# A change to a kernel

A Trainium2 kernel in raw Bass. Each change is traced through the code before it is run; then its result is given, and at the end why.

## The inputs

From the reference program:

~~~python
D_MODEL = 1024
BATCH = 1
SEQ = 1024
DEPTH = 2
DEC_BATCH = 8
DEC_SEQ = 8
PAST_LEN = 8192
PAGE_SIZE = 128
N_EVEN = (DEPTH + 1) // 2
N_ODD = DEPTH // 2
RET_HEADS = 4
RET_DK = D_MODEL // 16
RET_DV = D_MODEL // 8
RET_KEY = RET_HEADS * RET_DK
RET_VALUE = RET_HEADS * RET_DV
RET_CHUNK = 128
ROPE_BASE = 10000.0
LRU_WIDTH = D_MODEL // 2
LRU_BLOCKS = 8
LRU_BLOCK = LRU_WIDTH // LRU_BLOCKS
CONV_W = 4
LRU_C = 8.0
GLA_HEADS = 4
GLA_KEY = D_MODEL // 2
GLA_VALUE = D_MODEL
GLA_DK = GLA_KEY // GLA_HEADS
GLA_DV = GLA_VALUE // GLA_HEADS
GLA_RANK = 16
GLA_TAU = 16.0
GLA_CHUNK = 64
D_FF = 4 * D_MODEL
EPS = 1e-6
EVEN_IN = 2 * RET_KEY + 2 * RET_VALUE + 2 * LRU_WIDTH
EVEN_SPLITS = (RET_KEY, 2 * RET_KEY, 2 * RET_KEY + RET_VALUE, 2 * RET_KEY + 2 * RET_VALUE,
               2 * RET_KEY + 2 * RET_VALUE + LRU_WIDTH)
EVEN_MIX = RET_VALUE + LRU_WIDTH
ODD_IN = 2 * GLA_KEY + 2 * GLA_VALUE + GLA_RANK
kernel_name = 'hybrid_retention_rglru_gla_decode_step'
~~~

The reference program's inputs, by name, type and shape:

~~~text
x_prompt: float32 [1, 1024, 1024]
x_sample: float32 [8, 8, 1024]
state_ret: float32 [1, 8, 4, 64, 128]
state_lru: float32 [1, 8, 512]
state_conv: float32 [1, 8, 3, 512]
state_gla: float32 [1, 8, 4, 128, 256]
norm_mix: float32 [2, 1024]
norm_mlp: float32 [2, 1024]
norm_final: float32 [1024]
w_in_even: float32 [1, 1024, 2560]
w_out_even: float32 [1, 1024, 1024]
conv_w: float32 [1, 4, 512]
conv_b: float32 [1, 512]
lru_w_a: float32 [1, 8, 64, 64]
lru_b_a: float32 [1, 512]
lru_w_i: float32 [1, 8, 64, 64]
lru_b_i: float32 [1, 512]
lru_lambda: float32 [1, 512]
w_in_odd: float32 [1, 1024, 3088]
gla_w_gate2: float32 [1, 16, 512]
gla_b_gate: float32 [1, 512]
gla_norm: float32 [1, 256]
w_out_odd: float32 [1, 1024, 1024]
w_up: float32 [2, 1024, 4096]
w_down: float32 [2, 4096, 1024]
~~~

## The kernel

This version passes the check below. Parts that the changes do not touch are left out, as marked.

~~~python
from contextlib import ExitStack
import numpy as np
import concourse.bass as bass
from concourse import mybir
ALU = mybir.AluOpType
ACT = mybir.ActivationFunctionType
AX = mybir.AxisListType
F32 = mybir.dt.float32
F32R = mybir.dt.float32r
U32 = mybir.dt.uint32
P = 128
D = 1024
KT = D // P
SEQ = 1024
NS, LS = 8, 8
TS = NS * LS
T = SEQ + TS
PAST = 8192
EPS = 1e-6
GROUPS = [(0, 384), (384, 384), (768, T - 768)]
CH = 128
CHUNKS = [(c * CH, CH) for c in range(SEQ // CH)] + [(SEQ, TS)]
LAST = len(CHUNKS) - 1
RH, RDK, RDV = 4, 64, 128
HALF = RDK // 2
GH, GDK, GDV = 4, 128, 256
LT = 4
LEVELS = 7
SPLIT = 4
SLEVELS = 3
TAU = 16.0
FF = 4 * D
FCH = 4
NFC = FF // (FCH * P)
N_EVEN_IN = 20
N_OUT = 8
N_MLP = 2 * FF // P
N_ODD_IN = 25
B_EVEN_IN = 0
B_EVEN_OUT = B_EVEN_IN + N_EVEN_IN
B_MLP0 = B_EVEN_OUT + N_OUT
B_ODD_IN = B_MLP0 + N_MLP
B_ODD_OUT = B_ODD_IN + N_ODD_IN
B_MLP1 = B_ODD_OUT + N_OUT
N_STEPS = B_MLP1 + N_MLP
MLP_BODY = ([("up", 1, j) for j in range(4)] + [("down", 0, j) for j in range(4)]
            + [("up", 2, j) for j in range(4)] + [("down", 1, j) for j in range(4)])
MLP_HEAD = [("up", 0, j) for j in range(4)]
MLP_TAIL = [("up", 7, j) for j in range(4)] + [("down", 6, j) for j in range(4)] + [("down", 7, j) for j in range(4)]
MLP_TURNS = (NFC - 2) // 2
SECOND = (B_EVEN_IN + 1, B_MLP0 + 1, B_ODD_IN + 1, B_MLP1 + 1)
MS_BANK = (6, 7, 6)
def second(n):
    return isinstance(n, int) and n in SECOND
C_NORM = 0
C_CW = 40
C_CB = 56
C_BA = 60
C_BI = 64
C_LAM = 68
C_BG = 72
C_GN = 76
N_PRM = 78
A_ID, A_MASK, A_MASKS = 0, 128, 640
A_DQ, A_DQS, A_DK, A_DKS = 896, 1024, 1088, 1216
A_HM, A_OH, A_GC = 1280, 1284, 1292
N_CSA = 1294
G_ID, G_MASK = 0, P
G_MASKS = G_MASK + CH + LEVELS * CH // 2
G_OH = G_MASKS + TS + SLEVELS * TS // 2
G_RS = G_OH + NS
N_CSG = G_RS + TS
N_CST = max(N_CSA, N_CSG)
# ... lines 74 to 90 left out
def odd_units():
    units = [("low",)] + [("q", 0), ("k", 0), ("v", 0, 0), ("v", 0, 1)]
    for h in range(1, GH):
        units += [("q", h), ("k", h)] + ([("r", h - 2)] if h > 1 else []) + [("v", h, 0), ("v", h, 1)]
    return units + [("r", t) for t in range(GH - 2, 2 * GH)]
UNITS = odd_units()
UNIT_AT = {u: n for n, u in enumerate(UNITS)}
ORDER = [0, 1, 2, 3, 4, 5, 8, 6, 7]
PLACES = [(h, c) for h in range(GH) for c in ORDER]
PAIRS = NS // 2
def fillers(h):
    groups = lambda *units: [(UNIT_AT[u], g) for u in units for g in range(3)]
    if h == GH - 1:
        own = groups(*[("r", t) for t in range(GH - 2, 2 * GH)])
        counts = [2, 2, 2, 2, 2, 2, 3, 1, 2]
    else:
        own = groups(("q", h + 1), ("k", h + 1)) + (groups(("r", h - 1)) if h else [])
        own += groups(("v", h + 1, 0), ("v", h + 1, 1))
        counts = [1, 2, 1, 2, 1, 1, 3, 2, 2] if h else [1, 1, 1, 1, 1, 1, 2, 2, 2]
    assert len(own) == sum(counts)
    return [[own.pop(0) for _ in range(n)] for n in counts]
def prepare(e, turn):
    if e >= 3 * GH:
        return [], []
    x = lambda *vs: [i for v in vs for i in (("X", e, v), ("XE", e, v))]
    q = lambda *vs: [("Q", e, v) for v in vs]
    if turn == 0:
        return x(6, 5), x(4)
    if turn == 1:
        return [("KD", e), ("DE", e)] + x(3, 2) + q(6), [("P", e)] + q(5)
    return x(1) + [("XE", e, 0)] + q(4, 3), q(2, 1, 0)
def odd_schedule():
    S = lambda unit: [("S", UNIT_AT[unit], g) for g in range(3)]
# ... lines 124 to 128 left out
    s += [("L", 1, 0), ("L", 1, 1)] + v1[1:2] + first[5] + [("L", 1, 2)] + v1[2:]
    s += [("A", 0, 0), ("A2", 0, 0)] + prepare(1, 0)[0] + prepare(1, 0)[1] + [("SPA", 1, 0, 1)]
    for h in range(GH):
        fill = fillers(h)
        for p, c in enumerate(ORDER):
            k = 9 * h + p
            e = 3 * h + p // 3
            turn = (p + 1) % 3
            prep = prepare(e + 2 if turn == 0 else e + 1, turn)
            last = k == len(PLACES) - 1
            half = [("S", u, g, part) for u, g in fill[p] for part in range(2)]
            take = lambda n: [half.pop(0) for _ in range(min(n, len(half)))]
            soft = lines = None
            if h < GH - 1:
                if h == 0:
                    soft, lines = {0: 0, 1: 1, 2: 2}.get(p), None
                else:
                    soft, lines = {2: 0, 3: 1, 5: 2}.get(p), {1: 0, 2: 1, 4: 2}.get(p)
            if lines is not None:
                s.append(("L", h + 1, lines))
            if not last:
                s += [("A",) + PLACES[k + 1]] + take(1)
                s.append(("A2",) + PLACES[k + 1])
                if k + 1 == len(PLACES) - 1:
                    s += [("MIX", 0), ("MIX", 1)]
            if soft is not None:
                s.append(("SPD", h + 1, soft, soft + 1))
                if h == 0 and soft < 2:
                    s.append(("SPA", 1, soft + 1, soft + 2))
            if c == LAST:
                if len(half) > 3:
                    s += take(1)
                s += prep[0] + [("GNM", h, 1), ("B", h, c)]
                for i in range(PAIRS):
                    s += [("CO", h, i), ("CU", h, i)] + take(1)
                    if i == 0:
                        s += [("GN2", h, 1)]
                    if i == 1:
                        s += prep[1]
                s += half
            else:
                if last:
                    s += [("MIX", 3)] + take(2) + [("MIX", 4)]
                else:
                    s += take(1) + prep[0]
                if p % 3 == 0 and e:
                    s.append(("GNM",) + divmod(e - 1, 3))
                s += [("B", h, c)]
                if last:
                    s.append(("GN1", h, 2))
                s += half
                if p % 3 == 0 and e:
                    s.append(("GN2",) + divmod(e - 1, 3))
                s += prep[1]
                if k + 1 == len(PLACES) - 1:
                    s.append(("MIX", 2))
            if p % 3 == 2 and not last:
                s.append(("GN1", h, p // 3))
            if lines is not None:
                s.append(("SPA", h + 1, lines, lines + 1))
    s += [("GNM", GH - 1, 2), ("MIX", 5), ("GN2", GH - 1, 2), ("GMIX",), ("MIX", 6), ("MIX", 7)]
    return s
def build(nc, xT, ws, prm_in, csa, csg, cs_in, wla, wli, wg2_in, st_ret, st_lru, st_conv, st_gla,
          yT, retp_o, rets_o, lru_o, conv_o, glap_o, glas_o, x_spill):
    ctx = ExitStack()
    with ctx:
        def sb(name, shape, dt=F32):
            return ctx.enter_context(nc.sbuf_tensor(name, shape, dt))
        def freed(name, shape, dt=F32):
            with nc.sbuf_tensor(name, shape, dt) as t:
                return t
        def sem(name):
            return ctx.enter_context(nc.semaphore(name))
        X = sb("X", [P, 8, T])
        RA0 = freed("RA0", [P, 2, 8, T], F32R)
        GA = freed("GA", [P, 16, T])
        RA1 = sb("RA1", [P, 2, 8, T], F32R)
        EB = freed("EB", [P, 16, T])
        RB = sb("RB", [P, 2, 8, T], F32R)
        WR = sb("WR", [P, 2, 1024])
        WH = sb("WH", [P, 2, 1024], F32R)
        WL = sb("WL", [P, 2, 1024], F32R)
        CST = sb("CST", [P, N_CST])
        RS = sb("RS", [P, T])
        LW = freed("LW", [P, 2, 4, P])
        KV = freed("KV", [P, 768])
        MK = freed("MK", [P, 1024])
        TR = sb("TR", [P, T])
        PRM = sb("PRM", [P, N_PRM])
        ONES = sb("ONES", [P, P])
        ZERO = sb("ZERO", [P, 2])
        EPST = sb("EPST", [P, 2])
        N_SMALL = 3456
        EV = freed("EV", [P, N_SMALL])
        OD = sb("OD", [P, N_SMALL])
        SR = EV[:, 0:256].rearrange("p (a d) -> p a d", a=2)
        SC = EV[:, 256:768]
        KM = [EV[0:TS, 768:1024], EV[0:TS, 1368:1624]]
        SM = EV[:, 1024:1368]
        MIXED = [4, 5, 6, 7, 0, 1, 2, 3]
        PS = ctx.enter_context(nc.psum_tensor("PS", [P, 8, 512], F32))
        SQT = TR[:, :]
        CO = SM[:, 0:108].rearrange("p (f s w) -> p f s w", f=4, s=9)
        LO = SM[:, 108:144].rearrange("p (f s) -> p f s", f=4)
        H0 = SM[:, 144:176].rearrange("p (f s) -> p f s", f=4)
        CV = SM[:, 176:272].rearrange("p (f s w) -> p f s w", f=4, s=8)
        LV = SM[:, 272:336].rearrange("p (v f) -> p v f", f=4)
        TM = SM[:, 336:344]
# ... lines 237 to 242 left out
        ms_done, rs_log, rs_ready = sem("ms_done"), sem("rs_log"), sem("rs_ready")
# ... lines 244 to 251 left out
        conv_done, conv_copied, gates_done, gates_read = sem("conv_done"), sem("conv_copied"), sem("gates_done"), sem("gates_read")
# ... lines 253 to 270 left out
        gu_done, gs_updated, go_done, go_copied = sem("gu_done"), sem("gs_updated"), sem("go_done"), sem("go_copied")
        gn_sq, gn_ms, gn_log, gn_rs, gn_done = sem("gn_sq"), sem("gn_ms"), sem("gn_log"), sem("gn_rs"), sem("gn_done")
# ... lines 273 to 275 left out
        def prm(c):
            return PRM[:, c:c + 1]
        def grp(g):
            s, n = GROUPS[g]
            return slice(s, s + n)
        def bank_free(n, g, o, two, after_two):
            if two and o == 1:
                return 6 * n + g + 1
            if second(n - 1):
                return 6 * n - 12 + 2 * (g + 1)
            return 6 * n - 6 + (4 + g if after_two else 2 * (g + 1))
        def bank(n, g):
            return 3 + g if second(n) else g
        even = even_schedule()
        odd = odd_schedule()
        RST = [EB[:, 4 + a, 0:NS * P].rearrange("p (b d) -> p b d", b=NS) for a in range(2)]
        def even_tile(u):
            return X[:, u, :] if u < 8 else EB[:, u - 8, :]
        QD = EB[:, 14:16, :].rearrange("p a t -> p (a t)")[:, 0:2048].rearrange("p (c a n) -> p c a n", c=2, a=2)
# ... lines 295 to 297 left out
        GLR = GA[:, 6, :]
        gKM = GA[0:TS, 6, 0:NS * GDK].rearrange("p (b d) -> p b d", b=NS)
        gscr = GA[:, 7:16, :].rearrange("p a t -> p (a t)")
        at = [0]
        def take(n):
            at[0] += n
            return gscr[:, at[0] - n:at[0]]
# ... lines 305 to 309 left out
        GDEC = OD[:, 2944:2960]
        gRT = [OD[:, 2560:2944], OD[:, 3072:3456]]
        rounded = RA1[:, :, :, :].rearrange("p a t n -> p (a t n)")[0:96, 7 * T + at[0]:]
        GLH, WGH = rounded[:, 0:T], rounded[:, T:T + GH * GDK]
# ... lines 314 to 321 left out
        RING = [3 * t + g for t in range(8) for g in range(3) if (t, g) not in ((6, 2), (7, 2))]
        def odd_dst(u, g):
            unit = UNITS[u]
            if unit[0] == "low":
                return GLR[:, grp(g)]
            if unit[0] == "r":
                j = 3 * unit[1] + g
                if j not in RING:
                    return gRE[unit[1] - 6][:, 0:GROUPS[g][1]]
                return gRT[RING.index(j) % 2][:, 0:GROUPS[g][1]]
            dst = gQ(unit[1]) if unit[0] == "q" else gK(unit[1]) if unit[0] == "k" else gV(unit[2])
            return dst[:, grp(g)]
        def level_size(g, v):
            s, size = GROUPS[g]
            return size if 2 << v <= LS else min(size, SEQ - s)
        def halves(ap, v):
            w = ap.rearrange("p (b two n) -> p b two n", two=2, n=1 << v)
            return w[:, :, 0, :], w[:, :, 1, :]
        def turn_and_score(pe, mm, c, ident):
            s, n = CHUNKS[c]
            pe.wait_ge(decay_done, 1)
            pe.wait_ge(psum_free, 6 * 16)
            pe.wait_ge(csa_loaded, 16)
            if c:
                pe.wait_ge(s_updated, c)
                pe.wait_ge(kv_copied, 2 * c)
            for a in range(2):
                last = nc.tensor.transpose(PS[0:n, 3, 128 * a:128 * (a + 1)], EB[:, 12 + a, s:s + n], ident)
            last.then_inc(kv_turned, 1)
            for h in range(RH):
                last = nc.tensor.transpose(PS[0:n, 4, 128 * h:128 * (h + 1)], EB[:, 4 + h, s:s + n], ident)
            last.then_inc(kv_turned, 1)
            pe.wait_ge(qd_built, c + 1)
            if c:
                pe.wait_ge(sc_masked, c)
            for a in range(2):
                last = mm(PS[0:n, 5, 0:RH * n], EB[:, 2 + a, s:s + n], QD[:, c % 2, a, 0:RH * n], a == 0, a == 1)
            last.then_inc(sc_done, 1)
        def sample_bank(b, a):
            return ((7, 3), (4, 5))[b % 2][a]
        def place(h, c):
            return PLACES.index((h, c))
        def nth(*item):
            return sum(i[0] == item[0] for i in odd[:odd.index(item) + 1])
        def ahead(kind, *item):
            return sum(i[0] == kind for i in odd[:odd.index(item)])
        def softened(e):
            h, g = divmod(e, 3)
            return next(nth(*i) for i in odd if i[0] == "SPD" and i[1] == h and i[2] <= g < i[3])
        def update(h, c, pair=0):
            return (2 * PAIRS + 4) * h + {6: 10, 7: 11, LAST: 6 + pair}.get(c, c)
        def updates_before(item):
            k = sum(i[0] == "B" for i in odd[:odd.index(item)])
            return update(*PLACES[k - 1], pair=PAIRS - 1) + 1
        N_AHEAD = sum(i[0] == "L" for i in odd[:odd.index(("B", 0, 0))])
        def lg_bank(i):
            return 6 + i % 2 if i < N_AHEAD else 7
        def decays(e):
            return 7 * (e // 3) + (2, 4, 7)[e % 3]
        def exps(e, v):
            return 2 * sum(i[0] == "XE" and i[2] > 0 for i in odd[:odd.index(("XE", e, v)) + 1])
        def made(unit, g=2):
            return 6 * (B_ODD_IN + UNIT_AT[unit]) + 2 * (g + 1)
        block = ctx.enter_context(nc.Block())
        @block.sync
        def _(sp):
            def load(n, slot):
                sp.dma_start(WR[:, slot, :], ws[bass.ts(n, P), :]).then_inc(w_loaded[slot], 16)
# ... lines 390 to 396 left out
            for w, src in enumerate((wla, wli)):
                for half in range(2):
                    sp.dma_start(LW[64 * half:64 * (half + 1), w, :, 64 * half:64 * (half + 1)],
                                 src[half]).then_inc(lw_loaded, 16)
            with sp.Fori(1, N_STEPS // 2) as i:
                for slot in range(2):
# ... lines 403 to 416 left out
        def _(pool):
            def parts(n, half, slot, first):
                pool.wait_ge(w_loaded[slot], 16 * half + 16)
                if not first:
                    pool.wait_ge(gemm_done, 6 * n - 6)
                nc.gpsimd.tensor_tensor(WH[:, slot, :], WR[:, slot, :], ZERO[:, 0:1].to_broadcast([P, 1024]),
                                        ALU.add).then_inc(w_high, 1)
                pool.wait_ge(w_high, n + 1)
                nc.gpsimd.tensor_tensor(WL[:, slot, :], WR[:, slot, :], WH[:, slot, :].bitcast(F32),
                                        ALU.subtract).then_inc(w_split, 1)
# ... lines 427 to 444 left out
        def _(pe):
            def mm(out, lhsT, rhs, start, stop):
                return nc.tensor.matmul(out, lhsT, rhs, start=start, stop=stop, skip_group_check=True)
            def group(n, slot, g, src, tiles, w0, o=0, two=False, after_two=False, signal=2, part=None):
# ... lines 449 to 461 left out
                if part != 0:
                    last.then_inc(gemm_done, signal)
            def step(n, slot, src, after_two=False, norm=None):
                for g in range(3):
                    group(n, slot, g, src, range(KT), 0, after_two=after_two)
                    if g == 0 and norm is not None:
                        rms_end(norm)
            def first_step(n, src, f, norm=None, after_two=False, order=range(KT)):
                slot = n % 2
                pe.wait_ge(w_split, n + 1)
# ... lines 472 to 486 left out
            def rms_group(g):
                s, size = GROUPS[g]
                nc.tensor.matmul(PS[:, MS_BANK[g], 0:size], ONES[:, :], RS[:, s:s + size],
                                 start=True, stop=True).then_inc(ms_done, 1)
            def rms(r):
                pe.wait_ge(consts_set, 2)
                pe.wait_ge(square_used, 7 * (r + 1))
                rms_group(0)
                rms_group(1)
            def rms_end(r):
                pe.wait_ge(rs_log, 3 * r + 1)
                rms_group(2)
            def mlp(n0, layer, parts_of, norm):
                def one(kind, c, j, n, slot, alow, after_two, parts_of=None, norm=None):
                    if kind == "up":
                        if parts_of is not None:
# ... lines 503 to 545 left out
            def last_rms(g):
                s, size = GROUPS[g]
                pe.wait_ge(square_used, 7 * 4 + 7 * (g + 1))
                if g:
                    pe.wait_ge(rs_log, 3 * 4 + g)
                nc.tensor.matmul(PS[:, 7, 0:size], ONES[:, :], RS[:, s:s + size],
                                 start=True, stop=True).then_inc(ms_done, 1)
            ident = CST[:, A_ID:A_ID + P]
            for item in even:
                kind = item[0]
                if kind in "GS":
                    u = item[1]
                    if u == 0:
                        first_step(0, RA0, 0)
                    else:
                        for g in (range(3) if kind == "G" else [item[2]]):
                            group(u, u % 2, g, RA0, range(KT), 0)
                            if u == 1 and g == 1:
                                rms(0)
                        if u == 1:
                            rms_end(0)
                elif kind == "GATE":
                    f = item[1]
                    pe.wait_ge(conv_done, f + 1)
                    pe.wait_ge(lw_loaded, 64)
                    for g, (s, size) in enumerate(GROUPS):
                        if f == 0 and g == 0:
                            pe.wait_ge(psum_free, 6 * 2)
                        if f or g:
                            pe.wait_ge(gates_read, 2 * (3 * f + g))
                        for w in range(2):
                            nc.tensor.matmul(PS[:, 3 + w, 0:size], LW[:, w, f, :], EB[:, 12 + f, s:s + size],
                                             start=True, stop=True).then_inc(gates_done, 1)
                elif kind == "R1":
                    turn_and_score(pe, mm, item[1], ident)
                    c = item[1]
                    if c > 0:
                        pe.wait_ge(s_updated, c)
                        pe.wait_ge(o_copied, c)
                        for a in range(2):
                            mm(PS[:, 6, :], SR[:, a, :], QD[:, c % 2, a, :], a == 0, False)
                elif kind == "R2":
                    c = item[1]
                    pe.wait_ge(kv_copied, 2 * (c + 1))
                    for a in range(2):
                        mm(PS[:, 7 if a == 0 else 3, :], KV[:, 128 * a:128 * (a + 1)], KV[:, 256:768],
                           True, True).then_inc(u_done, 1)
                    pe.wait_ge(sc_masked, c + 1)
                    for h in range(RH):
                        last = mm(PS[:, 6, 128 * h:128 * (h + 1)], KV[:, 256 + 128 * h:256 + 128 * (h + 1)],
# ... lines 596 to 640 left out
            def score(h, c, levels):
# ... lines 642 to 646 left out
                for v in reversed(levels):
# ... lines 648 to 652 left out
                    out = flat[0:rows, at:at + n // 2].rearrange("p (b n) -> p b n", n=1 << v)
                    last = nc.tensor.matmul(out, keys[:, 0:rows], halves(both, v)[1], start=True, stop=True)
                return last
            ident = CST[:, G_ID:G_ID + P]
            for item in odd:
                kind = item[0]
                if kind == "S":
                    u, g = item[1:3]
                    n = B_ODD_IN + u
                    if len(item) == 4:
                        half = range(KT // 2 * item[3], KT // 2 * (item[3] + 1))
                        group(n, n % 2, g, RB, half, half[0], part=item[3])
                    elif u > 0:
                        group(n, n % 2, g, RB, range(KT), 0)
                        if u == 1 and g == 0:
                            rms_end(2)
                    elif g == 0:
                        first_step(n, RB, 3, 2, after_two=True)
                elif kind == "L":
                    h, g = item[1:]
                    s, size = GROUPS[g]
                    i = nth(*item) - 1
                    pe.wait_ge(gl_ready, 2)
                    if i < 2:
                        pe.wait_ge(rs_log, 3 * 3)
                    elif i < N_AHEAD:
                        pe.wait_ge(lg_read, i - 1)
                    else:
                        pe.wait_ge(gs_updated, updates_before(item))
                    nc.tensor.matmul(PS[:, lg_bank(i), 0:size], WGH[:, GDK * h:GDK * (h + 1)], GLH[:, s:s + size],
                                     start=True, stop=True).then_inc(lg_done, 1)
                elif kind == "A":
                    h, c = item[1:]
                    k = place(h, c)
                    s, n = CHUNKS[c]
                    g = c // 3
                    e = 3 * h + g
                    loc = s - GROUPS[g][0]
                    pe.wait_ge(qk_ready, nth("P", e))
                    pe.wait_ge(psum_free, made(("v", h, 1), g))
                    pe.wait_ge(csg_loaded, 16)
                    if k:
                        pe.wait_ge(gkv_copied, k)
                    nc.tensor.transpose(PS[0:n, 5, 0:128], gKD[e % 2][:, loc:loc + n], ident)
                    for v in range(2):
                        last = nc.tensor.transpose(PS[0:n, 5, 128 * (v + 1):128 * (v + 2)], gV(v)[:, s:s + n], ident)
                    last.then_inc(gkv_turned, 1)
                    if k:
                        pe.wait_ge(gsc_masked, k)
                    flat = PS[:, 3:5, :].rearrange("p a b -> p (a b)")
                    nc.tensor.matmul(flat[0:n, 0:n], gK(h)[:, s:s + n], gQ(h)[:, s:s + n], start=True, stop=True)
                    score(h, c, range(SPLIT, LEVELS) if c < LAST else ())
                elif kind == "A2":
                    h, c = item[1:]
                    score(h, c, range(SPLIT) if c < LAST else range(SLEVELS)).then_inc(gsc_done, 1)
                elif kind == "B":
# ... lines 709 to 724 left out
                    if u:
                        pe.wait_ge(gs_updated, u)
                    if c:
                        for v in range(2):
# ... lines 729 to 734 left out
                    if ahead("GNM", *item):
                        pe.wait_ge(gn_log, ahead("GNM", *item))
                    if ahead("L", *item):
                        pe.wait_ge(lg_read, ahead("L", *item))
                    mm(PS[:, 7, 0:256], kvt[:, 0:128], kvt[:, 128:384], True, True).then_inc(gu_done, 1)
                elif kind == "CO":
# ... lines 741 to 748 left out
                                      gSB[:, b, 128 * v:128 * (v + 1)], gQD[e % 2][:, loc:loc + LS],
                                      False, v == 1 and b == NS - 1)
                    if i == PAIRS - 1:
                        last.then_inc(go_done, 1)
                elif kind == "CU":
                    h, i = item[1:]
                    kvt = gKVT[place(h, LAST) % 2]
                    if i == 0:
                        pe.wait_ge(gkm_built, h + 1)
                        pe.wait_ge(gn_log, ahead("GNM", *item))
                    pe.wait_ge(gs_updated, update(h, LAST, i))
                    for j in range(2):
                        last = mm(PS[:, 7, 256 * j:256 * (j + 1)], gKM[:, 2 * i + j, :], kvt[0:TS, 128:384], j == 0, j == 1)
                    last.then_inc(gu_done, 1)
                elif kind == "GNM":
                    h, g = item[1:]
                    size = GROUPS[g][1]
                    pe.wait_ge(gn_sum, 3 * h + g + 1)
                    pe.wait_ge(gs_updated, update(h, (2, 5, 7)[g]) + 1)
                    nc.tensor.matmul(PS[:, 7, 0:size], ONES[:, :], gSQ[:, 0:size], start=True, stop=True).then_inc(gn_ms, 1)
            for m in range(N_OUT):
                n = B_ODD_OUT + m
                if m == 0:
                    first_step(n, RA1, 4)
                else:
                    step(n, n % 2, RA1)
            mlp(B_MLP1, 1, 5, 3)
            last_down(B_MLP1)
        @block.scalar
        def _(act):
            count = [0]
            def link(ins):
                count[0] += 1
                ins.then_inc(act_step, 1)
                act.wait_ge(act_step, count[0])
            A = nc.scalar.activation
            def high(f, k, dst, gain):
                scale = 1.0 if gain is None else prm(C_NORM + 8 * gain + k)
                A(dst[:, 0, k, :], X[:, k, :], ACT.Copy, scale=scale).then_inc(h_high, 1)
            def square(r, k, SQ):
                if k > 1:
                    act.wait_ge(square_used, 7 * r + k - 1)
                A(RS[:, :] if k == 0 else SQ, X[:, k, :], ACT.Square).then_inc(square_ready, 1)
            def rstd(r):
                act.wait_ge(consts_set, 2)
                for g, (s, size) in enumerate(GROUPS):
                    act.wait_ge(ms_done, 3 * r + g + 1)
                    A(RS[:, s:s + size], PS[:, MS_BANK[g], 0:size], ACT.Ln, bias=EPST[:, 0:1], scale=1.0 / D).then_inc(rs_log, 1)
                act.wait_ge(rs_log, 3 * (r + 1))
                for g in range(3):
                    A(RS[:, grp(g)], RS[:, grp(g)], ACT.Exp, scale=-0.5).then_inc(rs_ready, 1)
            def outputs(n0, f, gain, norm):
                for k in range(KT):
                    act.wait_ge(psum_free, 6 * (n0 + k + 1))
                    high(f, k, RB, gain)
                    square(norm, k, SQT)
                rstd(norm)
            def mlp(n0, layer, f, gain, norm):
                def one(n, v, tile):
                    for g, (s, size) in enumerate(GROUPS):
                        act.wait_ge(psum_free, 6 * n + 2 * (g + 1))
                        A(TR[:, grp(g)], TR[:, grp(g)], ACT.Square).then_inc(sq_done, 1)
                        act.wait_ge(sq_done, v + (g + 1))
                        A(RA1[:, 0, tile, s:s + size], TR[:, grp(g)], ACT.Copy).then_inc(a_high, 1)
# ... lines 813 to 831 left out
            def last_squares(n0, g, ms):
                s, size = GROUPS[g]
                for m in ms:
                    act.wait_ge(psum_free, 6 * (n0 + 60) + KT * g + m + 1)
                    if g == 0 and m == 0:
                        act.wait_ge(a_low, 96 + 96)
                    if m > 2:
                        act.wait_ge(square_used, 7 * 4 + 7 * g + m - 2)
                    elif m and g:
                        act.wait_ge(square_used, 7 * 4 + 7 * g)
                    dst = RS[:, grp(g)] if m == 0 else TR[:, 384 * (m % 2):384 * (m % 2) + size]
                    A(dst, X[:, m, grp(g)], ACT.Square).then_inc(square_ready, 1)
            def last_rstd(g):
                s, size = GROUPS[g]
                act.wait_ge(ms_done, 3 * 4 + g + 1)
                A(RS[:, grp(g)], PS[:, 7, 0:size], ACT.Ln, bias=EPST[:, 0:1], scale=1.0 / D).then_inc(rs_log, 1)
                act.wait_ge(rs_log, 3 * 4 + g + 1)
                A(RS[:, grp(g)], RS[:, grp(g)], ACT.Exp, scale=-0.5).then_inc(rs_ready, 1)
            def last_norm(n0):
                last_squares(n0, 0, range(KT))
                for g in (1, 2):
                    last_squares(n0, g, range(3))
                    last_rstd(g - 1)
                    last_squares(n0, g, range(3, KT))
                nc.scalar.preload_act_table(ACT.Ln)
                last_rstd(2)
# ... lines 858 to 862 left out
            def first_square(k):
                A(RS[:, :] if k == 0 else EB[:, 8 + k, :], X[:, k, :], ACT.Square).then_inc(square_ready, 1)
            for k in range(KT):
                act.wait_ge(x_loaded[k], 16)
                high(0, k, RA0, 0)
                if k >= 4:
                    first_square(k - 4)
            for k in range(4, KT):
                first_square(k)
            rstd(0)
            link(A(LV[:, 0, :], PRM[:, C_LAM:C_LAM + LT], ACT.Abs))
            link(A(LV[:, 1, :], LV[:, 0, :], ACT.Exp, scale=-1.0))
            A(LV[:, 2, :], LV[:, 1, :], ACT.Ln, bias=EPST[:, 1:2]).then_inc(lam_act, 1)
            for item in even:
                kind = item[0]
                if kind == "GATE":
                    f = item[1]
                    for g, (s, size) in enumerate(GROUPS):
                        for w in range(2):
                            act.wait_ge(gates_done, 2 * (3 * f + g) + w + 1)
                            A(EB[:, 4 + 4 * w + f, s:s + size], PS[:, 3 + w, 0:size], ACT.Sigmoid,
                              bias=prm((C_BA, C_BI)[w] + f)).then_inc(gates_read, 1)
                elif kind == "L1":
                    f = item[1]
                    act.wait_ge(gates_read, 6 * (f + 1))
                    act.wait_ge(lam_ready, 1)
                    act.wait_ge(conv_copied, f + 1)
                    link(A(X[:, f, :], EB[:, 4 + f, :], ACT.Tanh, scale=LV[:, 8, f:f + 1]))
                    A(EB[:, 4 + f, :], EB[:, 4 + f, :], ACT.Exp, scale=LV[:, 9, f:f + 1]).then_inc(l1_act, 1)
                elif kind == "L2":
                    f = item[1]
                    act.wait_ge(l1_dve, f + 1)
                    A(X[:, f, :], X[:, f, :], ACT.Sqrt).then_inc(sqrt_done, 1)
                    act.wait_ge(psum_free, 6 * (5 + f))
                    A(X[:, 4 + f, :], X[:, 4 + f, :], ACT.Gelu_apprx_tanh).then_inc(gelu_done, 1)
                    if f == LT - 1:
                        act.wait_ge(l2_done, LT)
                        act.dma_start(EB[:, 12:14, :], cs_in).then_inc(cs_loaded, 16)
                        act.dma_start(lru_o, LO).then_inc(stored, 16)
# ... lines 902 to 964 left out
            for item in odd:
# ... lines 966 to 1010 left out
                elif kind == "A":
# ... lines 1012 to 1015 left out
                    if k > 1:
                        then = PLACES[k - 2]
                        act.wait_ge(go_done, k - 1)
                        act.wait_ge(gu_done, update(*then, pair=PAIRS - 1) + 1)
                    A(gKVT[k % 2][0:n, :], PS[0:n, 5, 0:384], ACT.Copy).then_inc(gkv_copied, 1)
                    if c == 3:
# ... lines 1022 to 1024 left out
                    if c == 1 and h:
                        act.wait_ge(gs_updated, update(h - 1, 7) + 1)
                        act.dma_start(glap_o[h - 1], gST).then_inc(gp_stored, 16)
                elif (kind == "B" and item[2] < LAST) or (kind == "CO" and item[2] == PAIRS - 1):
# ... lines 1029 to 1035 left out
                    if c == 6:
                        act.wait_ge(gs_updated, update(h, LAST, PAIRS - 1) + 1)
                        act.dma_start(glas_o[h], gSB).then_inc(gsb_stored, 16)
                elif kind == "GN1":
# ... lines 1040 to 1046 left out
                elif kind == "GNM":
                    h, g = item[1:]
                    size = GROUPS[g][1]
                    act.wait_ge(gn_ms, 3 * h + g + 1)
                    A(gSQ[:, 0:size], PS[:, 7, 0:size], ACT.Ln, bias=EPST[:, 0:1], scale=1.0 / GDV).then_inc(gn_log, 1)
                    act.wait_ge(gn_log, 3 * h + g + 1)
                    A(gSQ[:, 0:size], gSQ[:, 0:size], ACT.Exp, scale=-0.5).then_inc(gn_rs, 1)
                elif kind == "S" and item[3:] != (0,):
# ... lines 1055 to 1059 left out
                elif kind == "MIX":
                    k = item[1]
                    if k == 0:
                        act.wait_ge(gsc_done, len(PLACES))
                        act.wait_ge(gkv_turned, len(PLACES))
                        act.wait_ge(gu_done, update(GH - 1, LAST, PAIRS - 1) + 1)
                        act.wait_ge(gmix_done, 18)
                    if k == 6:
                        act.wait_ge(gs_updated, update(GH - 1, 7) + 1)
                        act.dma_start(glap_o[GH - 1], gST).then_inc(gp_stored, 16)
                        act.wait_ge(gmix_done, 24)
# ... lines 1071 to 1079 left out
        def _(dve):
            V = nc.vector
            count = [0]
            def step(ins):
                count[0] += 1
                ins.then_inc(dve_step, 1)
            def settle():
                dve.wait_ge(dve_step, count[0])
            def link(ins):
                step(ins)
                settle()
            def low(f, k, dst, gain, at=None):
                dve.wait_ge(h_high, 8 * f + (k if at is None else at) + 1)
                hi = dst[:, 0, k, :].bitcast(F32)
                if gain is None:
                    V.tensor_tensor(dst[:, 1, k, :], X[:, k, :], hi, ALU.subtract).then_inc(h_low, 1)
                else:
                    V.scalar_tensor_tensor(dst[:, 1, k, :], X[:, k, :], prm(C_NORM + 8 * gain + k), hi,
                                           ALU.mult, ALU.subtract).then_inc(h_low, 1)
            def add_square(r, k, SQ):
                if k == 0:
                    return
                dve.wait_ge(square_ready, 8 * r + k + 1)
                if k > 1:
                    dve.wait_ge(square_used, 7 * r + k - 1)
                V.tensor_tensor(RS[:, :], RS[:, :], SQ, ALU.add).then_inc(square_used, 1)
            def project(n, g, dst, norm):
                s, size = GROUPS[g]
                dve.wait_ge(rs_ready, 3 * norm + g + 1)
                dve.wait_ge(gemm_done, 6 * n + 2 * (g + 1))
                V.tensor_tensor(dst, PS[:, bank(n, g), 0:size], RS[:, s:s + size], ALU.mult).then_inc(psum_free, 2)
            def outputs(n0, turn, f, gain, norm):
                for m in range(N_OUT):
                    dve.wait_ge(xr_loaded[m], 16 * (turn + 1))
                    for g, (s, size) in enumerate(GROUPS):
                        dve.wait_ge(gemm_done, 6 * (n0 + m) + 2 * (g + 1))
                        V.tensor_tensor(X[:, m, s:s + size], PS[:, g, 0:size], EB[:, m, s:s + size],
                                        ALU.add).then_inc(psum_free, 2)
                    if m:
                        low(f, m - 1, RB, gain)
                        add_square(norm, m - 1, SQT)
                low(f, KT - 1, RB, gain)
                add_square(norm, KT - 1, SQT)
            def mlp(n0, layer, f, gain, norm):
                def up(n, v, tile, first):
                    for g, (s, size) in enumerate(GROUPS):
                        if first:
                            dve.wait_ge(rs_ready, 3 * (norm - 1) + g + 1)
                        dve.wait_ge(gemm_done, 6 * n + 2 * (g + 1))
                        if not (first and layer == 0):
# ... lines 1130 to 1136 left out
                def down(n, j, last=False):
                    for o in range(2):
                        for g, (s, size) in enumerate(GROUPS):
                            dve.wait_ge(gemm_done, 6 * n + 3 * o + g + 1)
                            dve.wait_ge(psum_free, 6 * n - 12)
                            x = X[:, 2 * j + o, s:s + size]
                            V.tensor_tensor(x, PS[:, g, 0:size], x, ALU.add).then_inc(psum_free, 1)
                        k = 2 * j + o
                        if last and k:
                            if f is not None:
                                low(f, k - 1, RB, gain)
                            add_square(norm, k - 1, SQT)
# ... lines 1149 to 1167 left out
            def last_add(g, m):
                s, size = GROUPS[g]
                dve.wait_ge(square_ready, 8 * 4 + KT * g + m + 1)
                if m > 1:
                    dve.wait_ge(square_used, 7 * 4 + 7 * g + m - 1)
                V.tensor_tensor(RS[:, grp(g)], RS[:, grp(g)], TR[:, 384 * (m % 2):384 * (m % 2) + size],
                                ALU.add).then_inc(square_used, 1)
            def scale_out(g, k):
                dve.wait_ge(rs_ready, 3 * 4 + g + 1)
                V.scalar_tensor_tensor(X[:, k, grp(g)], X[:, k, grp(g)], prm(C_NORM + 32 + k), RS[:, grp(g)],
                                       ALU.mult, ALU.mult).then_inc(y_ready, 1)
            def last_down(n0):
# ... lines 1180 to 1193 left out
                for k in range(KT):
                    scale_out(2, k)
            V.memset(LW[:, :, :, :], 0.0).then_inc(lw_zero, 1)
            V.memset(ONES[:, :], 1.0).then_inc(consts_set, 1)
            V.memset(EPST[:, 0:1], EPS).then_inc(consts_set, 1)
            V.memset(EPST[:, 1:2], 1.0).then_inc(consts_set, 1)
            def first_add(k):
                dve.wait_ge(square_ready, k + 1)
                if k > 1:
                    dve.wait_ge(square_used, k - 1)
                V.tensor_tensor(RS[:, :], RS[:, :], EB[:, 8 + k, :], ALU.add).then_inc(square_used, 1)
# ... lines 1205 to 1226 left out
            def by_chunk(ap):
                return ap[:, 0:SEQ].rearrange("p (c n) -> p c n", n=CH)
            def times_table(out, in_, col, cols):
                step(V.tensor_tensor(by_chunk(out), by_chunk(in_),
                                     CST[:, col:col + CH].unsqueeze(1).to_broadcast([P, LAST, CH]), ALU.mult))
                step(V.tensor_tensor(out[:, SEQ:T], in_[:, SEQ:T], CST[:, cols:cols + TS], ALU.mult))
            def spread_queries(c):
                s, n = CHUNKS[c]
                if c > 1:
                    dve.wait_ge(o_done, c - 1)
                for a in range(2):
                    last = V.tensor_tensor(QD[:, c % 2, a, 0:RH * n].rearrange("p (h n) -> p h n", h=RH),
                                           EB[:, a, s:s + n].unsqueeze(1).to_broadcast([P, RH, n]),
                                           CST[:, A_HM:A_HM + RH].unsqueeze(2).to_broadcast([P, RH, n]), ALU.mult)
                    if a == 0:
                        step(last)
                settle()
                last.then_inc(qd_built, 1)
            def mask_scores(c):
                s, n = CHUNKS[c]
                col = A_MASK if c < LAST else A_MASKS
                dve.wait_ge(sc_done, c + 1)
                if c:
                    dve.wait_ge(o_done, c)
                V.tensor_tensor(SC[0:n, 0:RH * n], PS[0:n, 5, 0:RH * n], CST[0:n, col:col + RH * n],
                                ALU.mult).then_inc(sc_masked, 1)
# ... lines 1253 to 1384 left out
            def gate(j):
                t, g = j // 3, j % 3
                dve.wait_ge(r_silu, j + 1)
                r = odd_dst(UNIT_AT[("r", t)], g)
                V.tensor_tensor(X[:, t, grp(g)], X[:, t, grp(g)], r, ALU.mult).then_inc(gmix_done, 1)
# ... lines 1390 to 1392 left out
            for item in odd:
                kind = item[0]
                if kind == "S" and item[3:] != (0,):
                    u, g = item[1:3]
                    n = B_ODD_IN + u
                    if UNITS[u][0] == "r":
# ... lines 1399 to 1404 left out
                        if j in RING:
                            waiting.append(j)
                    elif UNITS[u][0] == "q":
                        s, size = GROUPS[g]
# ... lines 1409 to 1449 left out
                    def to_last(a, b, n):
                        w = gB(h)[:, s + a:s + b].rearrange("p (c n) -> p c n", n=n)
                        return V.tensor_tensor(gKD[e % 2][:, a:b].rearrange("p (c n) -> p c n", n=n), w,
                                               w[:, :, n - 1:n].to_broadcast([P, (b - a) // n, n]), ALU.subtract)
# ... lines 1454 to 1531 left out
                elif kind == "B" and item[2] < LAST:
# ... lines 1533 to 1535 left out
                    if c == 0:
                        if h:
                            dve.wait_ge(gp_stored, 16 * h)
                        V.tensor_copy(gST, PS[:, 7, 0:256]).then_inc(gs_updated, 1)
                    else:
                        dve.wait_ge(gs_updated, u)
                        V.scalar_tensor_tensor(gST, gST, GDEC[:, c:c + 1], PS[:, 7, 0:256],
                                               ALU.mult, ALU.add).then_inc(gs_updated, 1)
                elif kind == "CU":
                    h, i = item[1:]
                    dve.wait_ge(gu_done, update(h, LAST, i) + 1)
                    for j in range(2):
                        b = 2 * i + j
# ... lines 1549 to 1552 left out
                    settle()
                    last.then_inc(gs_updated, 1)
                elif kind == "GN1":
                    h, g = item[1:]
# ... lines 1557 to 1570 left out
                elif kind == "MIX":
# ... lines 1572 to 1574 left out
                    if k == 6:
                        dve.wait_ge(go_done, len(PLACES))
                        dve.wait_ge(gp_stored, 16 * GH)
                    low(4, k, RA1, None)
# ... lines 1579 to 1587 left out
def constants():
    f32 = np.float32
    pos = np.concatenate([np.arange(SEQ), np.tile(PAST + np.arange(LS), NS)]).astype(f32)
    inv = (10000.0 ** (-np.arange(HALF) / HALF)).astype(f32)
    ang = (pos[None, :] * inv[:, None]).astype(f32).astype(np.float64)
    cs = np.stack([np.tile(np.cos(ang), (RH, 1)), np.tile(np.sin(ang), (RH, 1))], 1).astype(f32)
# ... lines 1594 to 1615 left out
    def level_mask(n, v):
        j, i = np.arange(n)[:, None], np.arange(n)[None]
        return (j >> (v + 1) == i >> (v + 1)) & ((j >> v) % 2 == 0) & ((i >> v) % 2 == 1)
# ... lines 1619 to 1626 left out
def tiles_in(w):
    k, n = w.shape
    return w.reshape(k // P, P, n // P, P).transpose(2, 1, 0, 3).reshape(n // P, P, k)
# ... lines 1630 to 1636 left out
    def mlp(layer):
        up = tiles_in(w_up[layer]).reshape(NFC, FCH, P, D)
        down = w_down[layer].reshape(NFC, FCH, P, FCH, 2, P).transpose(0, 3, 2, 4, 1, 5).reshape(NFC, FCH, P, D)
        order = [up[0]]
        for c in range(NFC - 1):
            order += [up[c + 1], down[c]]
        return np.concatenate(order + [down[NFC - 1]])
# ... lines 1644 to 1653 left out
def by_partition(w):
    w = w.reshape(w.shape[:-1] + (w.shape[-1] // P, P))
    return np.moveaxis(np.moveaxis(w, -1, 0), -1, 1)
def kernel(**inputs):
# ... lines 1658 to 1686 left out
    args = [nc.dram_tensor(k, v.shape, F32, kind="ExternalInput").ap() for k, v in arrays.items()]
    args += [nc.dram_tensor(k, s, F32, kind="ExternalOutput").ap() for k, s in outs.items()]
    args.append(nc.dram_tensor("x_spill", (P, KT, T), F32, kind="Internal").ap())
# ... lines 1690 to 1701 left out
~~~

## The check

Each version is built for the chip and then run in the instruction-level simulator with its race detector on. The run must end, and the outputs must be finite and agree with the reference within bounds. A version can fail by a data race, a semaphore race, a deadlock, NaN or inf, wrong values, a read of memory that it has not written, or a refusal by the build. The simulator fills memory that was never written with NaN and refuses most reads of bytes that still belong to an earlier tile. The race detector takes semaphore waits and drains, with what follows from them, as order. Queue order serves between TensorE's matmuls and transposes, except in the row-tile case below; on another engine it does not order a compute instruction's write after an earlier compute instruction's read, whatever the distance. It also counts as data races, when nothing orders them, two engines on one PSUM bank and 32-partition quadrant, reads included; two matmuls from different row tiles of one tiling mode into one bank and quadrant; and two Pool instructions in which different Q7 cores both read or both write the same 16 partitions, the cores being counted from each operand's start partition. A wait on an engine's compute instruction covers its earlier compute instructions. Most reads of SBUF or PSUM bytes last written under another tensor's name are refused, padding included.

## Change 1, to the kernel above

~~~diff
--- before.py
+++ after.py
@@ -155,30 +155,29 @@
                 s.append(("SPD", h + 1, soft, soft + 1))
                 if h == 0 and soft < 2:
                     s.append(("SPA", 1, soft + 1, soft + 2))
+            norm = p % 3 == 0 and e > 0
             if c == LAST:
                 if len(half) > 3:
                     s += take(1)
-                s += prep[0] + [("GNM", h, 1), ("B", h, c)]
+                s += prep[0] + [("B", h, c)]
                 for i in range(PAIRS):
                     s += [("CO", h, i), ("CU", h, i)] + take(1)
-                    if i == 0:
-                        s += [("GN2", h, 1)]
                     if i == 1:
                         s += prep[1]
-                s += half
+                s += half + [("GNM", h, 1)]
             else:
                 if last:
                     s += [("MIX", 3)] + take(2) + [("MIX", 4)]
-                else:
-                    s += take(1) + prep[0]
-                if p % 3 == 0 and e:
-                    s.append(("GNM",) + divmod(e - 1, 3))
-                s += [("B", h, c)]
+                elif not norm or len(half) > 1:
+                    s += take(1)
+                if p % 3 == 1 and k > 1:
+                    s.append(("GN2",) + divmod(e - 1, 3))
+                s += prep[0] + [("B", h, c)]
                 if last:
                     s.append(("GN1", h, 2))
                 s += half
-                if p % 3 == 0 and e:
-                    s.append(("GN2",) + divmod(e - 1, 3))
+                if norm:
+                    s.append(("GNM",) + divmod(e - 1, 3))
                 s += prep[1]
                 if k + 1 == len(PLACES) - 1:
                     s.append(("MIX", 2))
@@ -571,10 +570,12 @@
                     for g, (s, size) in enumerate(GROUPS):
                         if f == 0 and g == 0:
                             pe.wait_ge(psum_free, 6 * 2)
-                        if f or g:
-                            pe.wait_ge(gates_read, 2 * (3 * f + g))
+                            pe.wait_ge(rs_log, 3)
                         for w in range(2):
-                            nc.tensor.matmul(PS[:, 3 + w, 0:size], LW[:, w, f, :], EB[:, 12 + f, s:s + size],
+                            q = 2 * (3 * f + g) + w
+                            if q > 4:
+                                pe.wait_ge(gates_read, q - 4)
+                            nc.tensor.matmul(PS[:, 3 + q % 5, 0:size], LW[:, w, f, :], EB[:, 12 + f, s:s + size],
                                              start=True, stop=True).then_inc(gates_done, 1)
                 elif kind == "R1":
                     turn_and_score(pe, mm, item[1], ident)
@@ -879,8 +880,9 @@
                     f = item[1]
                     for g, (s, size) in enumerate(GROUPS):
                         for w in range(2):
-                            act.wait_ge(gates_done, 2 * (3 * f + g) + w + 1)
-                            A(EB[:, 4 + 4 * w + f, s:s + size], PS[:, 3 + w, 0:size], ACT.Sigmoid,
+                            q = 2 * (3 * f + g) + w
+                            act.wait_ge(gates_done, q + 1)
+                            A(EB[:, 4 + 4 * w + f, s:s + size], PS[:, 3 + q % 5, 0:size], ACT.Sigmoid,
                               bias=prm((C_BA, C_BI)[w] + f)).then_inc(gates_read, 1)
                 elif kind == "L1":
                     f = item[1]
~~~

### Trace

1. The hunks in order.
 - `odd_schedule`: adds `norm = p % 3 == 0 and e > 0`.
 - LAST branch: GNM(h,1) moves from before B to after the four CO/CU pairs and the remaining halves; GN2(h,1) leaves pair 0.
 - Other branch: one half S item may be held back before B on a norm place. GN2 moves to places with p % 3 == 1, before B. GNM moves from before B to after B and `half`. Touched, among others: bank 7, gSQ, `gn_ms`, `gn_log`, `gn_rs`, `gs_updated`, `gu_done`.
 - PE, GATE: banks become `3 + q % 5` (3 to 7), with a wait on `rs_log` 3 and `gates_read` at q - 4.
 - ACT, GATE: reads the same banks, waits on `gates_done` q + 1.
 - Not in the diff: the GNM bodies on PE and ACT, and those of B, CU and L.

2. GN2 indices. At p=4, e = 3h+1, so GN2(h,0). At p=7, e = 3h+2, so GN2(h,1). At p=1, e = 3h, so GN2(h-1,2), and `k > 1` drops h=0, p=1. GNM: p=3 gives (h,0), p=6 gives (h,1), p=0 gives (h-1,2). Each pair appears once, GNM before its GN2, with the tail still supplying (3,2). GN1(h,0) is at the end of p=2 and GN1(h,1) at the end of p=5, after GN2 at p=4, so gSQ is not refilled before its GN2 in list order. The counts agree.

3. The held-back half. At h=0, p=3, `counts` gives 1 group, so 2 halves; A takes one and one remains. `norm` is true and `len(half) > 1` is false, so it is issued after B by `s += half`. Every half is still emitted in order, part 0 before part 1. Nothing is lost.

4. GNM against bank 7, first trip h=0, p=3, c=3. The PE order is now B(0,3), one S half (part 1), GNM(0,0). B ends with `mm(PS[:, 7, 0:256], ...).then_inc(gu_done, 1)`. On DVE, B with c=3 does `V.scalar_tensor_tensor(gST, gST, GDEC..., PS[:, 7, 0:256], ...).then_inc(gs_updated, 1)`. That is update(0,3) = 3, so its completion brings `gs_updated` to 4.
GNM then writes `PS[:, 7, 0:size]`, 384 columns of the same bank. Does it wait for that DVE read? Its lines are `pe.wait_ge(gn_sum, 3 * h + g + 1)` = 1 and `pe.wait_ge(gs_updated, update(h, (2, 5, 7)[g]) + 1)` = update(0,2)+1 = 3. The value 3 is reached after chunk 2, before DVE reads chunk 3's product. In the old order GNM came before B(0,3), where 3 was the right number; the order changed and the number did not.

5. Could another wait between them cover the DVE read?
 - `gn_sum`: GN1(0,0) stands at the end of p=2, ahead of B(0,3) in the list that PE, ACT and DVE walk. Its body is left out, but its position puts it before the DVE update of chunk 3.
 - The S half: part 1 of a group whose part 0 went before B. The body of `group` is left out; the printed `bank_free` for an ordinary unit is `6 * n - 6 + 2 * (g + 1)`, the release of the same bank three groups earlier, which falls in an earlier place and so before this DVE update.
 - No L, CU or further B stands between.
 Nothing printed orders the DVE read of bank 7 before the PE write. The Trainium skill's PSUM page says that hardware does not arbitrate two engines on one bank and quadrant: they collide, and the collision is an error. Queue order on PE does not concern DVE.

6. Middle trip, h=0, LAST at p=6. PE order: B(0,8), four CO/CU pairs with the halves between them, GNM(0,1). The last CU waits for `gs_updated` ≥ update(0,LAST,3) = 9, then writes both halves of bank 7. DVE's CU for i=3 waits `gu_done` ≥ 10, and its finish makes `gs_updated` 10 (the reading lines are left out, but the `gu_done` wait and `gs_updated` increment bracket them). GNM(0,1) waits only for update(0,5)+1 = 6, already passed because CU needed 9. The same hole.

7. Trip across heads, h=1, p=0: B(1,0) is update 12, and DVE copies `PS[:, 7, 0:256]` into gST, bringing `gs_updated` to 13. GNM(0,2) waits for update(0,7)+1 = 12. B(1,0) itself waits on `u` in the hidden part, so 12 adds nothing. The same hole. Last trip: GNM(3,2) in the tail follows B(3,7), update 47, and waits 48, which is right.

8. The opposite direction: the next B after a GNM waits `gn_log` for `ahead("GNM", *item)`, so ACT's Ln read of bank 7 precedes the next B product. L waits `updates_before(item)` and is followed by B's `lg_read`. At h=1, p=4, L stands before A of that place and after GNM at p=3; does its bank-7 write wait for `gn_log`? `updates_before` counts only B items, up to B(1,3), and does not imply ACT's read of the mean square. The printed L lines hold no `gn_log` wait, so this is a second possible hole at bank 7: for h=1, `lines` is 2 at p=4 and L comes directly after the p=3 place. L(h+1,0) at p=1 likewise follows GNM(h-1,2) at p=0. Formerly B sat between, with its `gn_log` wait.

9. GATE banks. q = 0 to 4 take banks 3 to 7; q = 5 returns to bank 3 and waits `gates_read` ≥ 1, which is ACT's read of q = 0. q = 23, the last, takes bank 6 and waits 19, the read of q = 18, also bank 6. ACT uses the same q and bank. Banks 6 and 7 held the mean squares; `rs_log` ≥ 3 covers all three Ln reads. `rms_end(0)` is issued with unit 1; the position of GATE lies in the left-out `even_schedule`, but its `conv_done` need places it later. Banks 3 to 5 held unit 1, covered by `psum_free` 12. Later users 5, 6, 7 come after `decay_done` and, by `cs_loaded` following `l2_done`, most likely after every gate read. This hunk closes as far as printed.

10. Deadlock: GNM on PE waits `gn_sum` and, except in the tail, an already reached `gs_updated`; ACT and DVE meet the items in the same order. No cycle shows. Weighing: the unordered PE write of bank 7 against DVE's state update holds in every head and needs no lucky schedule for a detector that, between these two engines, takes only waits and drains, with what follows from them, as order. With early matmuls the state would also be wrong, but the race is met first, at GNM(0,0) after B(0,3). The forecast is a data race on PSUM bank 7.

Verdict before the run: it fails with a data race (chance of passing: 4 in 100).

### Result

The version failed with a data race.

~~~text
PsumBankConflict: PSUM bank conflict (core 0): DVE READ(PS) and the earlier PE WRITE(PS) both use PSUM bank 7, partitions 0-31, and nothing orders them: the earlier instruction is PE instruction #7375 and engine DVE is only synchronized with PE instructions through #7362.
Prior Instruction I-6066 :  PE Matmult wait:S[gs_updated]>=3 out=[dt.float32@PS_set+3584:[[4096, 128], [1, 384]]] in=[dt.float32@OD_set+1792:[[3456, 128], [1, 384]], dt.float32@ONES_set:[[128, 128], [1, 128]]] start_tensor_calc=True stop_tensor_calc=True tile_size=(128, 128) tile_position=(0, 0)  update:S[gn_ms]++1
Current Instruction I-15935 : DVE TensorScalarPtr wait:S[gs_updated]>=3 out=[dt.float32@OD_set+768:[[3456, 128], [1, 256]]] in=[dt.float32@OD_set+768:[[3456, 128], [1, 256]], dt.float32@OD_set+2947:[[3456, 128], [1, 1]], dt.float32@PS_set+3584:[[4096, 128], [1, 256]]] op0=AluOpType.mult reverse0=False op1=AluOpType.add reverse1=False apply_transpose=False is_tensor_scalar_addr=False is_scalar_tensor_tensor=True is_tensor_tensor_scan=False negate_second_output=False  update:S[gs_updated]++1
~~~

## Trying a fix

Steps 4 to 7 found this: PE #7375 is GNM(0,0), waiting `gs_updated` >= 3 and writing `PS+3584`, bank 7. DVE's `TensorScalarPtr` is chunk 3's update, which brings the count to 4. GNM must wait `updates_before(item)`. Step 8's L needs `gn_log` too.

~~~diff
--- before.py
+++ after.py
@@ -680,4 +680,5 @@
                         pe.wait_ge(lg_read, i - 1)
                     else:
+                        pe.wait_ge(gn_log, ahead("GNM", *item))
                         pe.wait_ge(gs_updated, updates_before(item))
                     nc.tensor.matmul(PS[:, lg_bank(i), 0:size], WGH[:, GDK * h:GDK * (h + 1)], GLH[:, s:s + size],
@@ -766,5 +767,5 @@
                     size = GROUPS[g][1]
                     pe.wait_ge(gn_sum, 3 * h + g + 1)
-                    pe.wait_ge(gs_updated, update(h, (2, 5, 7)[g]) + 1)
+                    pe.wait_ge(gs_updated, updates_before(item))
                     nc.tensor.matmul(PS[:, 7, 0:size], ONES[:, :], gSQ[:, 0:size], start=True, stop=True).then_inc(gn_ms, 1)
             for m in range(N_OUT):
~~~

GNM(0,0) now waits for 4, GNM(0,1) for 10, GNM(0,2) for 13 and the tail for 48, each the update last issued before it. L follows ACT's Ln read. All these counts come from earlier items, so no cycle shows. The main risk is a left-out line: the GN2 bodies or the gates of `("r", 6)` may still assume GN2(3,1) stands at the LAST place. Chance of passing: 77 in 100.

The patched version passed the check.

The run confirms both waits together under the check; the patched version was not run on a chip. GNM now waits for the state update, which cures the reported race and keeps the new item order and the gate rotation. The L wait was not tested alone, so its need is not proven. The forecast's worry about GN2 bodies and gates guessed at left-out lines.

## Why change 1 failed

The rule that decides is in both the check and the Trainium skill's PSUM page: two engines must not use one bank and quadrant unordered. Before the change, GNM stood ahead of B, so its fixed count named the latest update, and B's `gn_log` wait, or at the `LAST` place CU's, protected the mean square. By that page a chip would be harmed on overlap, with a collision error and mostly wrong read data; a matmul landing wholly earlier would replace the product.

The trace in hindsight. Step 4 decided it, with the right pair and counts. Steps 6 and 7 count the `LAST` place of head 0, the crossing into head 1 and the tail correctly; step 7 only misplaces the wait on `u`, which is printed as `pe.wait_ge(gs_updated, u)`, while the value of `u` is left out.

Step 8's second hole, L on bank 7 without a `gn_log` wait, was not run to a failure. The patched version closes it with `pe.wait_ge(gn_log, ahead("GNM", *item))`.

Step 7's value of `u` and step 9's "most likely" about later users of banks 5 to 7 rested on left-out lines. The patched version keeps the five-bank gate rotation, which settles step 9's doubt for the check only; it does not show the value of `u`.

To carry over. When a PSUM write is moved past another user of the same bank in an item list, recompute each semaphore count that was fixed for the old position, and check the next writer of that bank against the moved item's reader too.
